# A change to a kernel

A Trainium2 kernel in raw Bass. Each change is traced through the code before it is run; then its result is given, and at the end why.

## The inputs

From the reference program:

~~~python
D_MODEL = 1024
BATCH = 1
SEQ = 512
DEPTH = 1
DEC_BATCH = 1
DEC_SEQ = 32
PAST_LEN = 512
CHUNK = 64
Q_BLOCK = 128
EPS = 1e-6
NEG = -1e30
H_A = 8
DK_A = 64
DV_A = 2 * DK_A
H_B = 8
DK_B = 64
DV_B = 64
N_BUCKETS = 32
MAX_DIST = 128
N_BRANCH = 2
N_KEYS = 128
N_EXPERTS = N_KEYS * N_KEYS
PEER_HEADS = 8
PEER_TOPK = 16
D_QUERY = 256
PEER_BLOCK = 256
QA_W = H_A * 2 * DK_A
KA_W = H_A * 2 * DK_A
VA_W = H_A * DV_A
QB_W = H_B * DK_B
KB_W = H_B * DK_B
VB_W = H_B * DV_B
F_W = H_B
G_W = N_BRANCH * D_MODEL
PROJ_WIDTH = QA_W + KA_W + VA_W + QB_W + KB_W + VB_W + F_W + G_W
kernel_name = "diff_fox_peer_streaming_encoder_step"
_drawn_inputs = setup_inputs
def setup_inputs(seed: int = 0) -> dict:
    key = jax.random.key(seed)
    ks = jax.random.split(key, 26)
    f32 = jnp.float32
    def nrm(k, shape, scale):
        return jax.random.normal(k, shape, f32) * scale
    return {
        "x_prompt": nrm(ks[0], (BATCH, SEQ, D_MODEL), 1.0),
        "x_sample": nrm(ks[1], (DEC_BATCH, DEC_SEQ, D_MODEL), 1.0),
        "cache_a_k": nrm(ks[2], (DEPTH, DEC_BATCH, PAST_LEN, H_A, 2, DK_A), 1.0),
        "cache_a_v": nrm(ks[3], (DEPTH, DEC_BATCH, PAST_LEN, H_A, DV_A), 1.0),
        "cache_b_k": nrm(ks[4], (DEPTH, DEC_BATCH, PAST_LEN, H_B, DK_B), 1.0),
        "cache_b_v": nrm(ks[5], (DEPTH, DEC_BATCH, PAST_LEN, H_B, DV_B), 1.0),
        "cache_b_logf": jax.nn.log_sigmoid(3.0 + nrm(ks[6], (DEPTH, DEC_BATCH, PAST_LEN, H_B), 0.5)),
        "rel_bias": nrm(ks[7], (N_BUCKETS, H_A), 0.5),
        "w_in": nrm(ks[8], (DEPTH, D_MODEL, PROJ_WIDTH), D_MODEL ** -0.5),
        "b_f": 3.0 + nrm(ks[9], (DEPTH, H_B), 0.5),
        "lam_q1": nrm(ks[10], (DEPTH, DK_A), 0.1),
        "lam_k1": nrm(ks[11], (DEPTH, DK_A), 0.1),
        "lam_q2": nrm(ks[12], (DEPTH, DK_A), 0.1),
        "lam_k2": nrm(ks[13], (DEPTH, DK_A), 0.1),
        "subln_g": 1.0 + nrm(ks[14], (DEPTH, DV_A), 0.05),
        "w_pa": nrm(ks[15], (DEPTH, VA_W, D_MODEL), VA_W ** -0.5),
        "w_pb": nrm(ks[16], (DEPTH, VB_W, D_MODEL), VB_W ** -0.5),
        "w_o": nrm(ks[17], (DEPTH, D_MODEL, D_MODEL), D_MODEL ** -0.5),
        "norm1_g": 1.0 + nrm(ks[18], (DEPTH, D_MODEL), 0.05),
        "norm2_g": 1.0 + nrm(ks[19], (DEPTH, D_MODEL), 0.05),
        "peer_wq": nrm(ks[20], (DEPTH, D_MODEL, PEER_HEADS * D_QUERY), D_MODEL ** -0.5),
        "peer_subkeys": nrm(ks[21], (DEPTH, PEER_HEADS, 2, N_KEYS, D_QUERY // 2), (D_QUERY // 2) ** -0.5),
        "peer_u": nrm(ks[22], (DEPTH, N_EXPERTS, D_MODEL), D_MODEL ** -0.5),
        "peer_v": nrm(ks[23], (DEPTH, N_EXPERTS, D_MODEL), PEER_HEADS ** -0.5),
        "final_g": 1.0 + nrm(ks[24], (D_MODEL,), 0.05),
    }
def setup_inputs(seed=0):
    import zlib
    import numpy as np
    out = dict(_drawn_inputs(seed))
    spreads = {}
    factors = {'cache_b_logf': 4.621, 'lam_q1': 6.36}
    for name, (base, spread) in spreads.items():
        noise = np.random.default_rng([zlib.crc32(name.encode()), seed]).standard_normal(out[name].shape)
        drawn = base * np.exp(spread * noise) if base else spread * noise
        out[name] = __import__('jax').numpy.asarray(drawn.astype(out[name].dtype))
    for name, factor in factors.items():
        out[name] = (out[name] * factor).astype(out[name].dtype)
    return out
~~~

## The kernel

This version passes the check below. Parts that the changes do not touch are left out, as marked.

~~~python
import math
from contextlib import ExitStack
import concourse.bass as bass
import numpy as np
from concourse import mybir
F32 = mybir.dt.float32
I32 = mybir.dt.int32
U32 = mybir.dt.uint32
ALU = mybir.AluOpType
ACT = mybir.ActivationFunctionType
AX = mybir.AxisListType
P = 128
D = 1024
KT = D // P
SEQ = 512
DEC = 32
PAST = 512
NTOK = SEQ + DEC
TILES = 5
HEADS = 8
# ... lines 21 to 29 left out
TOPK = 16
WIDE_ROWS = 4
PAIRS = WIDE_ROWS * TOPK + (TOPK - WIDE_ROWS) * WIDE_ROWS
SLOTS = HEADS * TOPK
N_KEYS = 128
PC = 16
CW = 256
WBUFS = 3
RING = 8
BLOCK = 4
HALF = BLOCK // 2
DIAGS = 9
STAGES = 3
# ... lines 43 to 47 left out
SPLIT = (1,)
TOPS = [(t, half) for t in range(TILES) for half in range(2 if t in SPLIT or t == JOINT else 1)]
# ... lines 50 to 70 left out
ZSTAGES = 4
# ... lines 72 to 74 left out
def rows_of(t):
    return P if t < TILES - 1 else DEC
# ... lines 77 to 90 left out
PACKS = 4
S_NORM, S_TURN = 1 + PACKS + 1, 2 + PACKS + 1
# ... lines 93 to 97 left out
def weight_items(event):
    what, i, p = event
    if what == "project":
# ... lines 101 to 110 left out
def weight_of(event):
    what, i, p = event
    if what == "project":
# ... lines 114 to 118 left out
    if i == JOINT or what == "sample":
        return 1.0
    if i == 1 and (YPROJ <= p < NORM_X or QPROJ <= p < SCORE):
        return 5.0 if p < OPROJ else 3.5 if p < NORM_X else 3.0
    if i == 1 and ATTEND <= p < NORM_O:
        return 4.4
    if p == 0:
        return 4.0
# ... lines 127 to 133 stand in the diff
def wait_of(p):
    if ATTEND <= p < NORM_O or p >= TOP:
        return 5.0 if p < TOP else 4.0
    return 3.0 if p in (NORM_O, TURN_O, NORM_X, TURN_X) else 1.0
def spread(todo, cost, turns):
    total, done, n, out = sum(map(cost, todo)), 0.0, 0, []
# ... lines 140 to 147 left out
def make_plan():
    plan = [("norm_h", 0, 0), ("turn_h", 0, 0), ("lambdas", 0, 0)]
    for i in range(HEADS):
        plan += [("project", 0, GROUP_ITEMS[i]), ("toeplitz", i, 0)]
    behind = {0: [("bias", 0, 0)], 1: [("norm_h", 1, 0), ("load_x", 2, 0)], 6: [("turn_h", 1, 0), ("mask", 0, 0)]}
    for n, i in enumerate(GROUP_ITEMS[HEADS:]):
        plan += [("project", 0, i)] + behind.get(n, [])
    gates, queries, keys = ([("project", g, i) for i in items]
# ... lines 156 to 167 left out
    for t in range(JOINT):
        ahead = [("project", 1, i) for i in KEY_ITEMS[EARLY:]] if t == 0 else []
        if t == 1:
            ahead = [("project", KEPT_Q, i) for i in QUERY_ITEMS] + [("project", KEPT, i) for i in GATE_ITEMS]
        ahead += [("front", t + 1, p) for p in range(YPROJ)]
        if t + 1 == JOINT:
            ahead += [("sample", TILES - 1, p) for p in range(S_TURN + 1)]
        ahead += [("front", t + 1, p) for p in range(YPROJ, PIECES)]
        late = OPENING if t else 0
        parts = [[]] * late + spread(ahead, weight_of, SLOTS // HALF - FINISHED - late)
        if t == 0:
            plan.append(parts[0].pop(0))
        for b in range(SLOTS // HALF):
# ... lines 181 to 186 left out
            if t in SPLIT and b in LATE_AT[t]:
                plan.append(("late_top", t, LATE_AT[t].index(b)))
    for b in range(SLOTS // HALF):
# ... lines 190 to 194 left out
        if 26 <= b < 26 + 3 * 11 and b % 3 == 2:
            plan.append(("sample_top", TILES - 1, (b - 26) // 3))
        if b == 6:
            plan.append(("pack", TILES - 1, 0))
    for b in range(SLOTS // 4 // HALF):
        plan.append(("experts", TILES - 1, b))
        if b == CLOSED:
            plan.append(("finish", JOINT, 0))
    return plan + [("finish", TILES - 1, 0)]
# ... lines 204 to 213 left out
UNITS, SAVES, SAVED_BY = {}, {}, []
_n = 0
for _what, _g, _i in PLAN:
    if _what == "project":
# ... lines 218 to 222 left out
def landed_counts():
    count, out = [0] * WBUFS, []
    for n, _ in enumerate(WEIGHTS):
        count[n % WBUFS] += 16
        out.append(count[n % WBUFS])
    return out
LANDED = landed_counts()
def beside():
    out, stage, at = {}, "attend", None
    last = max(n for n, event in enumerate(PLAN) if event[0] == "front")
    for n, (what, i, p) in enumerate(PLAN):
        if what == "experts":
            at = (i, p)
            out[at] = "opening" if i and p < OPENING else stage if n < last else "nothing"
# ... lines 237 to 243 stand in the diff
                stage = "turn"
            out[at] = stage
# ... lines 246 to 257 stand in the diff
ADDERS = adder_counts()
def maker_counts():
    counts, out, stage = {"scalar": 0, "vector": 0}, [], beside()
    for s, (adder, n) in enumerate(ADDERS):
        who = "scalar" if stage[s // SLOTS, s % SLOTS // HALF] == "route" else "vector"
        counts[who] += adder == "tensor"
        out.append((who, counts[who]))
    return out
MAKERS = maker_counts()
def v_adds(who, s):
    return max([count for name, count in ADDERS[:s] if name == who], default=0)
# ... lines 269 to 387 left out
def build(nc, d):
    with ExitStack() as ctx:
        def sb(name, shape, dt=F32):
            return ctx.enter_context(nc.sbuf_tensor(name, shape, dt))
        def sem(name):
            return ctx.enter_context(nc.semaphore(name))
# ... lines 394 to 405 left out
        xb = sb("xb", [P, 2, D])
        spread_g = sb("spread_g", [P, 2, P])
        ident = sb("ident", [P, P])
# ... lines 409 to 419 left out
        vsum = sb("vsum", [P, D])
# ... lines 421 to 424 left out
        stage = sb("stage", [P, STAGES, BLOCK], I32)
# ... lines 426 to 435 left out
        sstat = sb("sstat", [P, 16])
# ... lines 437 to 443 left out
        most = max(cols_of_group(g) for g in range(len(GROUPS)))
# ... lines 445 to 460 left out
        xs = va[xs_rows, TILES - 1, :]
        xbs = qT[xs_rows, 0:D]
        tops = {(JOINT, half): JointTop(F, half) for half in range(2)}
        tops[TILES - 1, 0] = SampleTop(F, qT[:, D:D + 4 * P])
# ... lines 465 to 476 left out
        acc = psum("acc", 1024)
        w_landed = [sem(f"w_landed{i}") for i in range(WBUFS)]
        w_used = sem("w_used")
        x_landed = [sem(f"x_landed{t}") for t in range(TILES)]
# ... lines 481 to 549 left out
        row_landed = [sem(f"row_landed{r}") for r in range(RING)]
        seeded = sem("seeded")
        dotted = sem("dotted")
        gelued = sem("gelued")
        coef_set = sem("coef_set")
        gel_weighed = sem("gel_weighed")
        diag_scaled = sem("diag_scaled")
        v_added = sem("v_added")
        v_added_dve = sem("v_added_dve")
# ... lines 559 to 565 stand in the diff
        logf_saved = sem("logf_saved")
        skew = nc.dram_tensor("skew", (HEADS, P * (REL + 1)), F32, kind="Internal").ap()
        zt_all = [nc.dram_tensor(f"zt{t}", (P, 28, rows_of(t)), F32, kind="Internal").ap() for t in (0, TILES - 1)]
        zt_mid = nc.dram_tensor("zt_mid", (TILES - 2, P, 28, P), F32, kind="Internal").ap()
        h_kept = nc.dram_tensor("h_kept", (P, KT, n2), F32, kind="Internal").ap()
        zt_joint = nc.dram_tensor("zt_joint", (P, 16, WIDE), F32, kind="Internal").ap()
        zt = [zt_all[0]] + [zt_mid[t] for t in range(TILES - 2)] + [zt_all[1]]
# ... lines 573 to 589 left out
        def banks(t):
            return ps + ([acc[:, 0:512], acc[:, 512:1024]] if t == 0 else pz)
# ... lines 592 to 615 left out
        def slots_of(t):
            return SLOTS if t < 4 else SLOTS // 4
        @block.sync
        def _(sp):
# ... lines 620 to 639 left out
            def load_cache():
# ... lines 641 to 644 left out
                load_q(sp, TILES - 1)
# ... lines 646 to 648 left out
            ahead_of_kept = PLAN[:PLAN.index(("project", KEPT_Q, QUERY_ITEMS[0]))]
# ... lines 650 to 653 left out
            for n, (kind, piece) in enumerate(WEIGHTS):
# ... lines 655 to 660 left out
                if n == WBUFS:
                    sp.dma_start(va[64:96, TILES - 1, :], d["norm2_g"].broadcast_to([32, D])).then_inc(rows_landed, 16)
                    sp.dma_start(va[96:128, TILES - 1, :], d["final_g"].rearrange("(o n) -> o n", o=1).broadcast_to([32, D])
# ... lines 664 to 675 left out
        def _(pool):
            nc.gpsimd.memset(ident[:, :], 0.0).then_inc(zeroed, 1)
# ... lines 678 to 695 left out
            def gather(k, a, slot, waits):
                for who, value in waits:
                    pool.wait_ge(who, value)
                if waits:
                    pool.sem_inc(slot_free, 1)
# ... lines 701 to 703 left out
                ).then_inc(row_landed[slot], 16)
            def experts(t, b, h):
# ... lines 706 to 714 left out
                if h == 0:
                    if q >= STAGES:
                        pool.wait_ge(dotted, s0 - BLOCK * (STAGES - 1))
# ... lines 718 to 720 left out
                for k in range(HALF * h, HALF * h + HALF):
                    s = s0 + k
                    waits = []
                    if s >= RING:
                        who, count = ADDERS[s - RING]
                        waits = [(dotted, s - RING + 1), (adders[who], count)]
                    gather(k, a, s % RING, waits)
# ... lines 728 to 731 left out
        def _(act):
            steps = [0]
            def step(ins):
                steps[0] += 1
                ins.then_inc(act_step, 1)
                act.wait_ge(act_step, steps[0])
# ... lines 738 to 742 left out
            def rms_root_(rows, a, b):
                norms[0] += 1
                act.wait_ge(ssq_mean, norms[0])
                nc.scalar.activation(sstat[rows, a:b], sst[rows, a:b], ACT.Sqrt).then_inc(rms_root, 1)
# ... lines 747 to 784 left out
            def keep_h(_, __):
                act.wait_ge(h_stored, 8 * TILES)
# ... lines 787 to 790 left out
            def project(g, i):
# ... lines 792 to 799 left out
                for m, unit in enumerate(units_of(g, i)):
                    z = UNITS[g, i] + m
                    bank = pz[z % 2]
# ... lines 803 to 818 left out
                    else:
# ... lines 820 to 824 left out
                        else:
                            b, turn = (SAVES[g, i] + m) % ZSTAGES, (SAVES[g, i] + m) // ZSTAGES
# ... lines 827 to 834 left out
                    if kind in z_first:
# ... lines 836 to 844 left out
                        else:
                            act.dma_start(zt_mid[1:3, :, k0, :].rearrange("t p q -> p t q"),
                                          dst[:, 0, 0:2 * P].rearrange("p (t q) -> p t q", q=P)).then_inc(z_saved[b], 16)
                            act.dma_start(zt[TILES - 1][:, k0, :], dst[:, 0, 2 * P:n]).then_inc(z_saved[b], 16)
# ... lines 849 to 855 left out
            def attend(t, s):
# ... lines 857 to 871 left out
            def sample(p):
# ... lines 873 to 903 left out
            def turn_o(t, j):
                nq = rows_of(t)
                bank = po if j == 1 else pt
                act.wait_ge(o_turned, 3 * t + j + 1)
                src = bank[:, 0:4 * nq].rearrange("p (k q) -> p k q", k=4)
# ... lines 909 to 913 left out
            def front(t, p):
# ... lines 915 to 920 left out
                elif ATTEND <= p < NORM_O:
                    attend(t, p - ATTEND)
# ... lines 923 to 925 left out
                elif p == TURN_O:
# ... lines 927 to 932 left out
                    act.dma_start(xb[0:nq, t % 2, :], x_rows(t)).then_inc(xres_landed, 16)
                    turn_o(t, 1)
                    turn_o(t, 2)
                elif p == NORM_X:
# ... lines 937 to 939 left out
                    rms_sum(xb[0:nq, t % 2, :], x2[0:nq, :], slice(0, nq), 0)
# ... lines 941 to 945 left out
                elif p == TURN_X:
                    for half, bank in enumerate((pt, po)):
                        act.wait_ge(xb_turned, 2 * t + half + 1)
                        nc.scalar.activation(fa(t).xbT[:, 4 * half:4 * half + 4, 0:nq],
                                             bank[:, 0:4 * nq].rearrange("p (k q) -> p k q", k=4), ACT.Copy
# ... lines 951 to 960 left out
                elif p == SCORE:
# ... lines 962 to 967 left out
                    if t == JOINT:
                        act.wait_ge(sc_mm, 4 * t + 5)
                        nc.scalar.activation(tops[TILES - 1, 0].sc, pt[:, 0:512].rearrange("p (k q) -> p k q", k=4), ACT.Copy
# ... lines 971 to 974 left out
            def pack_sample():
                t = TILES - 1
                act.wait_ge(xb_ready, t + 1)
                act.wait_ge(y_saved, 16 * (t - 1))
                for q in range(4):
                    act.dma_start(xb[DEC * q:DEC * q + DEC, t % 2, :], xbs).then_inc(packed, 16)
# ... lines 981 to 984 left out
            def sample_top(i):
                if i == 10:
                    a = tops[TILES - 1, 0]
                    act.wait_ge(g_shift, turn_of(TILES - 1) + 1)
                    nc.scalar.activation(a.gex, a.gsh, ACT.Exp).then_inc(g_exp, 1)
            def gelu(slot, count):
                act.wait_ge(dotted, count)
                nc.scalar.activation(gel[:, slot:slot + 1], dots[:, slot:slot + 1], ACT.Gelu).then_inc(gelued, 1)
            def make_diag(t, s):
                slot, j, n = s % RING, s % SLOTS, ADDERS[s][1]
                made = MAKERS[s][1]
                act.wait_ge(gelued, s + 1)
                nc.scalar.activation(gelw[:, slot:slot + 1], gel[:, slot:slot + 1], ACT.Copy,
                                     scale=gw[:, t % 2, j:j + 1]).then_inc(gel_weighed, 1)
                if n > DIAGS:
                    act.wait_ge(v_added, n - DIAGS)
                act.wait_ge(gel_weighed, made)
                nc.scalar.activation(diag[:, (n - 1) % DIAGS, :], ident[:, :], ACT.Copy,
                                     scale=gelw[:, slot:slot + 1]).then_inc(diag_scaled, 1)
            def experts(t, b, h):
                s0 = SLOTS * t + BLOCK * b + HALF * h
                for s in range(s0, s0 + HALF):
                    gelu(s % RING, s + 1)
                for s in range(s0, s0 + HALF):
                    if ADDERS[s][0] == "tensor" and MAKERS[s][0] == "scalar":
# ... lines 1010 to 1020 stand in the diff
            load_x(1, 0)
            act_stages = {"toeplitz": toeplitz, "bias": load_bias, "lambdas": lambdas, "load_x": load_x, "norm_h": norm_h, "turn_h": turn_h, "project": project, "front": front, "keep_h": keep_h, "load_h": load_h, "late_top": late_top}
            for what, t, p in PLAN:
                if what == "experts":
                    experts(t, p // 2, p % 2)
                elif what in act_stages:
                    act_stages[what](t, p)
                elif what == "sample":
                    sample(p)
# ... lines 1030 to 1037 left out
            act.wait_ge(y_saved, 16 * TILES)
        @block.tensor
        def _(pe):
# ... lines 1041 to 1047 left out
            def spread_row(nq, row):
                for c, bank in enumerate((pt, po)):
                    last = nc.tensor.matmul(bank[0:nq, 0:512], spread_g[64:128, row, 0:nq],
                                            va[64:128, TILES - 1, c * 512:(c + 1) * 512], start=True, stop=True)
# ... lines 1052 to 1060 left out
            def turn_h(t, _):
# ... lines 1062 to 1068 left out
                for half, bank in enumerate((pt, po)):
                    for k in range(4):
                        f = 4 * half + k
                        last = nc.tensor.transpose(bank[:, k * r:(k + 1) * r], xin[0:r, t % 2, f * P:(f + 1) * P],
                                                   ident[0:r, 0:r])
                    last.then_inc(h_turned, 1)
            def project(g, i):
# ... lines 1076 to 1085 left out
                for m, unit in enumerate(units_of(g, i)):
                    z = UNITS[g, i] + m
                    bank = pz[z % 2]
                    if z >= 2:
                        pe.wait_ge(z_stored, z - 1)
                    for j, x in enumerate(unit):
                        if g > 1:
# ... lines 1093 to 1097 left out
                            for src, cols, to in parts:
                                for k in range(KT):
                                    last = nc.tensor.matmul(bank[:, to], wb[:, k, x * P:(x + 1) * P], src[:, k, cols],
                                                            start=(k == 0), stop=(k == KT - 1))
                            continue
                        for k in range(KT):
                            if kind in ("va", "vb"):
                                r = rows_of(x)
                                out, left, right = bank[0:r, j * CW:(j + 1) * CW], hT[g][:, k, h_cols(x)], wb[:, k, :]
                            else:
                                w = 16 if kind == "f" else P
                                left = wb.rearrange("p k c -> p (k c)")[:, 16 * k:16 * k + 16] if kind == "f" else wb[:, k, x * P:x * P + w]
                                out, right = bank[0:w, j * n:(j + 1) * n], hT[g][:, k, :]
# ... lines 1111 to 1113 left out
                pe.sem_inc(w_used, 1)
            def attend(t, step_):
                nq, nk = rows_of(t), keys_of(t)
                cols = slice(0, nq)
                if step_ == 0:
                    if t:
                        pe.wait_ge(sc_stored, 4 * t)
                    pe.wait_ge(z_stored, UNITS[group_of(t) if t < 2 else KEPT, CHUNKS])
                    pe.wait_ge(h_stored, 8 * 2)
                    pe.wait_ge(bias_ready, 1)
# ... lines 1124 to 1130 stand in the diff
                    for n in pair:
                        h, m = (n // 2, n % 2) if n < 16 else ((n - 16) // 2, n % 2)
                        half = slice(64 * m, 64 * m + 64)
                        q, kk = (q_of(t)[:, 0:8, :], kaT) if n < 16 else (q_of(t)[:, 8:12, :], kbT)
                        nc.tensor.matmul(score_bank(t, n)[0:nq, 0:nk], q[half, h, cols], kk[half, h, 0:nk],
                                         start=True, stop=False)
# ... lines 1137 to 1144 left out
                def add_bias(n):
                    s = score_bank(t, n)
                    h = n // 2
                    if n < 16:
                        if t == 0:
                            last = nc.tensor.matmul(s[0:nq, 0:P], ident[0:nq, 0:nq], bias[0:nq, h, P:2 * P],
                                                    start=False, stop=True)
                        else:
                            last = nc.tensor.matmul(s[0:nq, nk - 2 * P:nk], ident[0:nq, 0:nq], bias[0:nq, h, :],
                                                    start=False, stop=True)
                    else:
                        last = nc.tensor.matmul(s[0:nq, nk - nq:nk], ident[:, 0:nq], causal[:, 0:nq],
# ... lines 1157 to 1159 left out
                def turn(u):
# ... lines 1161 to 1168 left out
                    for j in tiles:
                        last = nc.tensor.transpose(pt[:, j * nq:(j + 1) * nq], p[0:nq, j * P:(j + 1) * P],
                                                   ident[0:nq, 0:nq])
# ... lines 1172 to 1192 left out
                if before:
                    turn(before[0])
                if todo:
                    biases(todo)
                if len(before) > 1:
                    turn(before[1])
                for i in range(len(before)):
                    pv(before[i], i == 1)
            def sample(p):
                t = TILES - 1
                q = q_of(t)
                eye = ident[0:DEC, 0:DEC]
# ... lines 1205 to 1223 left out
                def biases(step_):
                    at = [(i, slice(DEC * i, DEC * i + DEC)) for i in range(4)]
                    if step_ < 2:
                        for m in range(2):
                            s = sample_bank(m)
                            for i, rows in at:
                                h = 4 * step_ + i
                                nc.tensor.matmul(s[rows, PAST - P:PAST], eye, bias[0:DEC, h, 0:P], start=False, stop=True)
                            for i, rows in at:
# ... lines 1233 to 1250 left out
                def turn(u):
# ... lines 1252 to 1263 left out
                    nc.tensor.transpose(sample_tail(u)[0:DEC, 3 * P:4 * P], src[:, PAST:NTOK], ident[:, :]).then_inc(turned, 1)
# ... lines 1265 to 1302 left out
            def front(t, p):
# ... lines 1304 to 1314 left out
                elif YPROJ <= p < OPROJ:
# ... lines 1316 to 1329 left out
                    pe.sem_inc(w_used, 1)
# ... lines 1331 to 1338 left out
                    pe.sem_inc(w_used, 1)
                elif OPROJ <= p < NORM_X:
# ... lines 1341 to 1353 left out
                    pe.sem_inc(w_used, 1)
                elif p == NORM_X:
                    if t == 0:
                        pe.wait_ge(h_stored, 8 * TILES)
                    pe.wait_ge(rows_landed, 32)
                    spread_row(nq, 0).then_inc(g2_spread, 1)
                elif p == TURN_X:
                    pe.wait_ge(xb_ready, t + (2 if t == JOINT else 1))
                    for half, bank in enumerate((pt, po)):
                        for k in range(4):
                            f = 4 * half + k
                            last = nc.tensor.transpose(bank[:, k * nq:(k + 1) * nq],
                                                       xb[0:nq, t % 2, f * P:(f + 1) * P], ident[0:nq, 0:nq])
                        last.then_inc(xb_turned, 1)
                    if t == JOINT:
                        for f in range(KT):
                            last = nc.tensor.transpose(banks(t)[0][:, f * DEC:(f + 1) * DEC], xbs[:, f * P:(f + 1) * P],
                                                       ident[xs_rows, xs_rows])
                        last.then_inc(xb_turned, 1)
                elif QPROJ <= p < SCORE:
# ... lines 1374 to 1386 left out
                    pe.sem_inc(w_used, 1)
                elif p == SCORE:
# ... lines 1389 to 1403 left out
                    pe.sem_inc(w_used, 1)
            def seed(t):
                nq = rows_of(t)
                if t:
                    pe.wait_ge(acc_read, t)
                else:
                    pe.wait_ge(sc_stored, 4)
                rows, row = (xs_rows, xs) if t > JOINT else (slice(0, P), x2[:, :])
                for c in range(2):
                    last = nc.tensor.matmul(acc[0:nq, c * 512:(c + 1) * 512], ident[rows, rows],
# ... lines 1414 to 1448 stand in the diff
            for what, t, p in PLAN:
                if what in ("experts", "finish") and held and not (what == "finish" and t < TILES - 1):
                    experts(*held)
                    held = None
                if what == "experts":
                    if t == 0 and p == 0:
                        seed(0)
                    held = (t, p // 2, p % 2)
                elif what == "finish" and t < TILES - 1:
                    seed(t + 1)
                elif what == "sample":
# ... lines 1460 to 1462 left out
                    sample(p)
# ... lines 1464 to 1469 left out
        def _(dve):
            steps = [0]
            def step(ins):
                steps[0] += 1
                ins.then_inc(dve_step, 1)
                dve.wait_ge(dve_step, steps[0])
            norms = [0]
            sums = [0]
            def rms_mean(rows, a, b, width, from_act=True):
# ... lines 1479 to 1481 left out
                nc.vector.tensor_scalar(sst[rows, a:b], sst[rows, a:b], 1.0 / width, EPS, ALU.mult, ALU.add
                                        ).then_inc(ssq_mean, 1)
            def rms_invert(rows, a, b):
                norms[0] += 1
                dve.wait_ge(rms_root, norms[0])
                r, t = sstat[rows, a:b], newton[rows, 0:b - a]
                step(nc.vector.reciprocal(r, r))
                step(nc.vector.tensor_tensor(t, r, r, ALU.mult))
                step(nc.vector.tensor_tensor(t, t, sst[rows, a:b], ALU.mult))
                step(nc.vector.tensor_scalar(t, t, -0.5, 1.5, ALU.mult, ALU.add))
                step(nc.vector.tensor_tensor(r, r, t, ALU.mult))
            neglam = lams[:, 5:6]
            def lambdas(_, __):
# ... lines 1495 to 1498 left out
                for j in range(2):
                    a = lamw[:, 2 * j * DKA:(2 * j + 1) * DKA]
                    nc.vector.tensor_tensor_reduce(out=a, in0=a, in1=lamw[:, (2 * j + 1) * DKA:(2 * j + 2) * DKA],
                                                   scale=1.0, scalar=0.0, op0=ALU.mult, op1=ALU.add,
# ... lines 1503 to 1506 left out
                step(nc.vector.tensor_scalar(colsub[:, :], colsub[:, :], 1.0 - LAMBDA_INIT, None, ALU.mult))
# ... lines 1508 to 1510 left out
            def decay_operands(n, src, k0, nq, q0, c0):
                for r in (0, 32):
                    step(nc.vector.tensor_scalar(ckey[r:r + 16, k0:k0 + n], src, decay[:, 0:1], decay[:, 1:2],
                                                 ALU.mult, ALU.add))
                step(nc.vector.tensor_scalar(cqry[:, c0:c0 + nq], src[:, q0:q0 + nq], decay[:, 2:3], decay[:, 3:4],
                                             ALU.mult, ALU.add))
            def norm_h(t, _):
                rms_mean(slice(0, rows_of(t)), t, t + 1, D)
            def turn_h(t, _):
                r = rows_of(t)
                rms_invert(slice(0, r), t, t + 1)
                nc.vector.tensor_scalar(xin[0:r, t % 2, :], xin[0:r, t % 2, :], sstat[0:r, t:t + 1], None, ALU.mult
                                        ).then_inc(x_normed, 1)
            def project(g, i):
                if g < len(GROUPS) and i == (KEY_ITEMS[1] if g else 1):
# ... lines 1526 to 1537 left out
                    step(nc.vector.tensor_tensor_scan(cscan_g[:, 0:prompt], ones_g[:, 0:prompt], flog_g[:, 0:prompt],
                                                      carry[:, 0:1] if g else 0.0, ALU.mult, ALU.add))
                    step(nc.vector.tensor_copy(carry[:, :], cscan_g[:, prompt - 1:prompt]))
                    decay_operands(prompt, cscan_g[:, 0:prompt], c0, prompt, 0, c0)
            def open_attention(t):
                nq = rows_of(t)
                if t == TILES - 1:
# ... lines 1545 to 1549 left out
                    step(nc.vector.tensor_tensor_scan(a.cscan, a.ones16, a.flog, 0.0, ALU.mult, ALU.add))
# ... lines 1551 to 1553 left out
                for odd in range(2):
                    cq = cqry[:, tile_cols(t)].rearrange("p (o q) -> p o q", o=1).broadcast_to([16, HEADS // 2, nq])
                    pick = decay[:, 4 + 4 * odd:8 + 4 * odd].rearrange("p (h o) -> p h o", o=1).broadcast_to([16, HEADS // 2, nq])
                    nc.vector.tensor_tensor(foxq[32 * odd:32 * odd + 16, :, 0:nq], cq, pick, ALU.mult).then_inc(foxq_ready, 1)
            def attend(t, s, waiting):
# ... lines 1559 to 1575 left out
                for i, u in enumerate(STEPS[s - 2] if s >= 2 else ()):
# ... lines 1577 to 1580 left out
                    nc.vector.tensor_scalar(dst, po[0:nq, DVB * i:DVB * i + dv], rinv[0:nq, r:r + 1],
                                            None, ALU.mult).then_inc(o_stored, 1)
# ... lines 1583 to 1589 left out
            def sample(p):
# ... lines 1591 to 1605 left out
                if u in (1, 2):
                    w = u - 1
                    dve.wait_ge(pv_done, 16 * t + w + 1)
                    nc.vector.tensor_scalar(joint.oaS[:, P * w:P * w + P], po[:, 0:DVA], rinv[:, 2 * w:2 * w + 1], None,
                                            ALU.mult).then_inc(o_stored, 1)
# ... lines 1611 to 1626 left out
                elif p == S_TURN:
                    rms_invert(slice(0, P), 0, 2)
                    oa_h = joint.oaS.rearrange("p (h e) -> p h e", h=2)
                    nc.vector.tensor_tensor(oa_h, oa_h, sstat[:, 0:2].rearrange("p (h o) -> p h o", o=1)
                                            .broadcast_to([P, 2, DVA]), ALU.mult).then_inc(oa_normed, 1)
# ... lines 1632 to 1643 left out
            def add_x(t, c):
                nq = rows_of(t)
                dve.wait_ge(o_mm, 4 * t + c + 1)
                cc = slice(c * CW, (c + 1) * CW)
# ... lines 1648 to 1667 left out
            def top(t, i, half=0):
                par = t % 2
                a, turn = tops[t, half], turn_of(t, half)
# ... lines 1671 to 1727 left out
                else:
# ... lines 1729 to 1732 left out
                    dve.wait_ge(g_exp, turn + 1)
                    gexp, part = a.gex, slice(sums_at, sums_at + heads)
                    step(nc.vector.tensor_reduce(sst[:, part], gexp, AX.X, ALU.add))
                    step(nc.vector.reciprocal(sstat[:, part], sst[:, part]))
                    nc.vector.tensor_tensor(gw[:, par, here].rearrange("p (h s) -> p h s", h=heads), gexp,
                                            sstat[:, part].rearrange("p (h o) -> p h o", o=1)
                                            .broadcast_to([P, heads, TOPK]), ALU.mult).then_inc(route_ready, 1)
            def front(t, p, waiting=None):
                nq = rows_of(t)
                if ATTEND <= p < NORM_O:
                    attend(t, p - ATTEND, waiting)
                elif p == NORM_O:
                    dve.wait_ge(o_stored, 16 * t + 16)
                    step(nc.vector.tensor_tensor(fa(t).sq[0:nq, :], fa(t).oa[0:nq, :], fa(t).oa[0:nq, :], ALU.mult))
# ... lines 1747 to 1749 left out
                elif p == TURN_O:
                    rms_invert(slice(0, nq), 0, 8)
                    oa_h = fa(t).oa[0:nq, :].rearrange("p (h e) -> p h e", h=HEADS)
                    nc.vector.tensor_tensor(oa_h, oa_h, sstat[0:nq, 0:8].rearrange("p (h o) -> p h o", o=1)
                                            .broadcast_to([nq, HEADS, DVA]), ALU.mult).then_inc(oa_normed, 1)
# ... lines 1755 to 1764 left out
                elif p == TURN_X:
# ... lines 1766 to 1770 left out
                    for c, bank in enumerate((pt, po)):
                        cc = slice(c * 512, (c + 1) * 512)
                        last = nc.vector.scalar_tensor_tensor(xb[0:nq, t % 2, cc], x2[0:nq, cc], sstat[0:nq, 0:1],
                                                              bank[0:nq, 0:512], ALU.mult, ALU.mult)
                    last.then_inc(xb_ready, 1)
                    if t == JOINT:
                        for c, bank in enumerate((pt, po)):
                            cc = slice(c * 512, (c + 1) * 512)
                            last = nc.vector.scalar_tensor_tensor(xbs[:, cc], xs[:, cc], sstat[xs_rows, 1:2],
                                                                  bank[xs_rows, 0:512], ALU.mult, ALU.mult)
# ... lines 1781 to 1783 left out
            def dot(t, slot, landed):
                dve.wait_ge(row_landed[slot], landed)
                u = ring[:, slot, 0:D]
                nc.vector.tensor_tensor_reduce(out=u, in0=u, in1=xb[:, t % 2, :], scale=1.0, scalar=0.0,
                                               op0=ALU.mult, op1=ALU.add, accum_out=dots[:, slot:slot + 1]
                                               ).then_inc(dotted, 1)
            def weigh(t, slot, parity, g, gelus, adds):
                nq = rows_of(t)
                if adds is not None:
                    dve.wait_ge(v_added, adds)
                dve.wait_ge(gelued, gelus)
                pick = ident if t < TILES - 1 else sel32
                nc.vector.tensor_scalar(diag[:, parity, 0:nq], pick[:, 0:nq], gel[:, slot:slot + 1], g,
                                        ALU.mult, ALU.mult).then_inc(coef_set, 1)
            def add_v(t, slot, turn, g, gelus, coefs, adds):
                dve.wait_ge(gelued, gelus)
                c = coefd[:, turn:turn + 1]
                nc.vector.tensor_scalar(c, gel[:, slot:slot + 1], g, None, ALU.mult).then_inc(coefd_set, 1)
                dve.wait_ge(coefd_set, coefs)
                v = ring[:, slot, D:2 * D]
                if adds is None:
                    if t:
                        dve.wait_ge(summed, t)
                    last = nc.vector.tensor_scalar(vsum[:, :], v, c, None, ALU.mult)
                else:
                    dve.wait_ge(v_added_dve, adds)
                    last = nc.vector.scalar_tensor_tensor(vsum[:, :], v, c, vsum[:, :], ALU.mult, ALU.add)
                last.then_inc(v_added_dve, 1)
            def dots_of(t, b, h):
                for k in range(HALF * h, HALF * h + HALF):
                    s = SLOTS * t + BLOCK * b + k
                    dot(t, s % RING, 16 * (s // RING + 1))
            def weights(t, b, h):
                for k in range(HALF * h, HALF * h + HALF):
                    s = SLOTS * t + BLOCK * b + k
                    who, n = ADDERS[s]
                    weight = gw[:, t % 2, BLOCK * b + k:BLOCK * b + k + 1]
                    if who == "tensor" and MAKERS[s][0] == "vector":
                        weigh(t, s % RING, (n - 1) % DIAGS, weight, s + 1, n - DIAGS if n > DIAGS else None)
                    elif who == "vector":
                        add_v(t, s % RING, n % STAGES, weight, s + 1, n, None if n == v_adds("vector", SLOTS * t) + 1 else n - 1)
            def experts(t, b, h):
                if b == SLOTS // BLOCK // 2 and h == 0 and (t, 1) in TOPS:
                    dve.wait_ge(route_ready, turn_of(t, 1) + 1)
                if b == 0 and h == 0:
                    dve.wait_ge(route_ready, turn_of(t) + 1)
                    if t == TILES - 1:
                        dve.wait_ge(packed, 16 * 4)
                dots_of(t, b, h)
            def finish(t):
                nq = rows_of(t)
# ... lines 1835 to 1848 stand in the diff
                if what == "experts":
                    experts(t, p // 2, p % 2)
                    waiting = (t, p // 2, p % 2)
                    coming = PLAN[n + 1]
                    if coming[0] != "front" or not ATTEND <= coming[2] < NORM_O:
                        weights(*waiting)
# ... lines 1855 to 1858 left out
                elif what == "sample":
                    sample(p)
# ... lines 1861 to 1911 left out
~~~

## The check

Each version is built for the chip and then run in the instruction-level simulator with its race detector on. The run must end, and the outputs must be finite and agree with the reference within bounds. A version can fail by a data race, a semaphore race, a deadlock, NaN or inf, wrong values, a read of memory that it has not written, or a refusal by the build. The simulator fills memory that was never written with NaN and refuses most reads of bytes that still belong to an earlier tile.

## Change 1, to the kernel above

~~~diff
--- before.py
+++ after.py
@@ -127,7 +127,7 @@
     if ATTEND <= p < NORM_O:
         return 5.0
     if p >= TOP:
-        return 4.0 if i in SPLIT else 6.0
+        return 4.0 if i in SPLIT else 8.5
     if OPROJ <= p < NORM_X or QPROJ <= p < SCORE:
         return 1.8
     return 4.0 if p in (NORM_O, TURN_O, NORM_X, TURN_X) else 3.5
@@ -237,7 +237,7 @@
         elif at and what == "project":
             out[at] = stage = "project"
         elif at and what == "sample":
-            out[at] = stage = "turn" if p >= S_NORM else "sample"
+            out[at] = stage = "turn" if p >= S_NORM else "attend"
         elif at and what == "front":
             stage = "attend" if p < NORM_O else "route" if p >= TOP else "project"
             if p in (NORM_O, TURN_O, NORM_X, TURN_X):
@@ -246,12 +246,13 @@
             if p == PIECES - 1:
                 stage = "nothing"
     return out
-ON_VECTOR = {"sample": (0, 1, 3, 4, 6), "project": (0, 1, 2, 3, 4, 5, 6, 7), "attend": (1, 3, 6), "route": (), "turn": (), "nothing": (1, 4, 6),
+ON_VECTOR = {"project": (0, 1, 2, 3, 4, 5, 6, 7), "attend": (1, 3, 6), "route": (), "turn": (), "nothing": (1, 4, 6),
              "opening": (0, 1, 2, 3, 4, 5, 6, 7)}
+ROWS = SLOTS * (TILES - 1) + SLOTS // 4
 def adder_counts():
     counts, out, stage = {"tensor": 0, "vector": 0}, [], beside()
-    for s in range(SLOTS * (TILES - 1) + SLOTS // 4):
-        who = "vector" if s % 8 in ON_VECTOR[stage[s // SLOTS, s % SLOTS // HALF]] else "tensor"
+    for s in range(ROWS):
+        who = "vector" if s % 8 in ON_VECTOR[stage[s // SLOTS, s % SLOTS // HALF]] and s < ROWS - HALF else "tensor"
         counts[who] += 1
         out.append((who, counts[who]))
     return out
@@ -559,7 +560,6 @@
         coefd_set = sem("coefd_set")
         adders = {"tensor": v_added, "vector": v_added_dve}
         acc_read = sem("acc_read")
-        y_ready = sem("y_ready")
         summed = sem("summed")
         y_saved = sem("y_saved")
         kv_saved = sem("kv_saved")
@@ -1010,11 +1010,13 @@
                         make_diag(t, s)
             def finish(t):
                 nq = rows_of(t)
+                if t == TILES - 1:
+                    step(nc.scalar.activation(sstat[0:nq, 15:16], ident[0:nq, 0:1], ACT.Sqrt))
                 act.wait_ge(summed, t + 1)
                 act.wait_ge(dotted, SLOTS * t + slots_of(t))
                 rms_sum(xb[0:nq, t % 2, :], acc[0:nq, :], slice(0, nq), 8)
                 rms_root_(slice(0, nq), 8, 9)
-                act.wait_ge(y_ready, t + 1)
+                act.wait_ge(acc_read, t + 1)
                 out = d["o_y"][P * t:P * t + nq, :]
                 act.dma_start(out, xb[0:nq, t % 2, :]).then_inc(y_saved, 16)
             load_x(0, 0)
@@ -1124,7 +1126,7 @@
                     pe.wait_ge(q_landed, 16 * (t + 1))
                     pe.wait_ge(foxq_ready, 2 * t + 2)
                     if t >= 2:
-                        pe.wait_ge(y_ready, t - 1)
+                        pe.wait_ge(acc_read, t - 1)
                 def scores(pair):
                     if pair[-1] >= 4:
                         pe.wait_ge(exped, 24 * t + pair[-1] - 3)
@@ -1414,35 +1416,42 @@
                                             row[:, c * 512:(c + 1) * 512], start=True, stop=False,
                                             skip_group_check=True)
                 last.then_inc(seeded, 1)
-            def add_v(t, slot, parity, maker, count):
+            def add_v(t, slot, parity, maker, count, ends=False):
                 nq = rows_of(t)
                 pe.wait_ge(diag_scaled if maker == "scalar" else coef_set, count)
                 for c in range(2):
                     last = nc.tensor.matmul(acc[0:nq, c * 512:(c + 1) * 512], diag[:, parity, 0:nq],
                                             ring[:, slot, D + c * 512:D + (c + 1) * 512],
-                                            start=False, stop=False, skip_group_check=True)
+                                            start=False, stop=ends, skip_group_check=True)
                 last.then_inc(v_added, 1)
+                if ends:
+                    pe.wait_ge(v_added, count)
+                    pe.sem_inc(summed, 1)
             def close(t):
                 nq = rows_of(t)
                 pick = ident if t < TILES - 1 else sel32
                 pe.wait_ge(v_added_dve, v_adds("vector", SLOTS * t + slots_of(t)))
                 for c in range(2):
                     last = nc.tensor.matmul(acc[0:nq, c * 512:(c + 1) * 512], pick[:, 0:nq],
-                                            vsum[:, c * 512:(c + 1) * 512], start=False, stop=True,
+                                            vsum[:, c * 512:(c + 1) * 512], start=False, stop=t < TILES - 1,
                                             skip_group_check=True)
-                last.then_inc(summed, 1)
+                if t < TILES - 1:
+                    last.then_inc(summed, 1)
                 coming = min(t + 1, JOINT)
                 pe.wait_ge(xbT_stored, 2 * coming + 2)
                 if coming == JOINT:
                     pe.wait_ge(sc_stored, 4 * JOINT + 5)
                 spread_row(nq, 1).then_inc(gf_spread, 1)
             def experts(t, b, h):
+                ends = b == slots_of(t) // BLOCK - 1 and h
+                if ends and t == TILES - 1:
+                    close(t)
                 for k in range(HALF * h, HALF * h + HALF):
                     s = SLOTS * t + BLOCK * b + k
                     who, n = ADDERS[s]
                     if who == "tensor":
-                        add_v(t, s % RING, (n - 1) % DIAGS, *MAKERS[s])
-                if b == slots_of(t) // BLOCK - 1 and h:
+                        add_v(t, s % RING, (n - 1) % DIAGS, *MAKERS[s], ends=s == ROWS - 1)
+                if ends and t < TILES - 1:
                     close(t)
             pe_stages = {"toeplitz": toeplitz, "turn_h": turn_h, "project": project, "front": front}
             held = None
@@ -1835,14 +1844,12 @@
                 rms_mean(slice(0, nq), 8, 9, D)
                 rms_invert(slice(0, nq), 8, 9)
                 dve.wait_ge(summed, t + 1)
-                nc.vector.tensor_scalar(xb[0:nq, t % 2, :], acc[0:nq, :], sstat[0:nq, 8:9], None, ALU.mult
-                                        ).then_inc(acc_read, 1)
-                dve.wait_ge(acc_read, t + 1)
                 dve.wait_ge(gf_spread, t + 1)
                 for c, bank in enumerate((pt, po)):
                     cc = slice(c * 512, (c + 1) * 512)
-                    last = nc.vector.tensor_tensor(xb[0:nq, t % 2, cc], xb[0:nq, t % 2, cc], bank[0:nq, 0:512], ALU.mult)
-                last.then_inc(y_ready, 1)
+                    last = nc.vector.scalar_tensor_tensor(xb[0:nq, t % 2, cc], acc[0:nq, cc], sstat[0:nq, 8:9],
+                                                          bank[0:nq, 0:512], ALU.mult, ALU.mult)
+                last.then_inc(acc_read, 1)
             dve_stages = {"lambdas": lambdas, "mask": mask_bias, "norm_h": norm_h, "turn_h": turn_h, "project": project}
             waiting = None
             for n, (what, t, p) in enumerate(PLAN):
~~~

### Trace

1. The hunks, in order.
- `weight_of`: the `p >= TOP` weight for tiles outside `SPLIT` goes from 6.0 to 8.5. Only `PLAN` and what is derived from it move.
- `beside`: sample pieces before `S_NORM` now carry stage "attend".
- `ON_VECTOR`: the key "sample" goes. `ROWS` is new, and the last `HALF` slots are forced to "tensor".
- Semaphore `y_ready` is removed. `acc_read` replaces it in ACT `finish`, PE `attend` and DVE `finish`.
- ACT `finish`, last tile: a Sqrt step writes `sstat[0:nq, 15:16]` from `ident`.
- PE `add_v`: new argument `ends`, used for `stop`, for a wait on `v_added` and for `pe.sem_inc(summed, 1)`.
- PE `close`: on the last tile no stop and no `summed`. PE `experts` calls it before the last pair.
- DVE `finish`: a `tensor_scalar` and two `tensor_tensor` become two `scalar_tensor_tensor` reading `acc` and `pt`/`po`.

2. The counts. `ROWS` = 128*4 + 32 = 544, the same range as before. The last slots are s = 542 and 543, residues 6 and 7. Under "nothing" (1, 4, 6), slot 542 was a vector row and is now a tensor row; 543 stays tensor. The last vector row is s = 540 (residue 4). Could a lookup still ask for "sample"? The printed assignments to `stage` now give "turn" or "attend" for a sample event, so every printed stage has a key.

3. The plan weight. Does 8.5 break an order? `spread` takes the cost and emits the same `todo`; each engine walks the same `PLAN`. Its body and some consumers are left out, so landing positions cannot be formed. Nothing printed turns this into a fault.

4. The early `close` on the last tile. `slots_of(4)` = 32, 32 // 4 = 8 blocks, so `ends` is true at b = 7, h = 1, holding s = 542 and 543. `close(4)` first waits `v_added_dve` for `v_adds("vector", 544)`, which is the count of s = 540. DVE does that row in b = 7, h = 0, and it needs the gelu of 540 and its gathered row. No part of it waits for the matmuls of 542 or 543, so there is no cycle. `vsum` is complete because no vector row follows. The accumulation order changes, not the sum: s = 542 and 543 are added after `vsum` with start=False.

5. The waits of the removed `y_ready`. For tile t, `acc_read` now rises once, on the second `scalar_tensor_tensor`, after both halves have read `acc` and `pt`/`po` and written `xb`. VectorE is strict FIFO per the Trainium skill, and the old `y_ready` sat on the same kind of last instruction. `seed(t+1)` waits `acc_read` >= t+1, PE `attend(t)` waits t-1, and the ACT store waits t+1: each now covers the later event. Does `seed` waiting longer make a cycle? DVE needs `gf_spread` t+1, which PE issues in `close(t)` before `seed(t+1)`. It closes there.

6. The added Sqrt step. It writes column 15 of `sstat` at t = 4. The statistics of `finish` are in 8:9. Routing sums may use column 15 through `sums_at`, whose line is left out, but DVE finished that routing before the dots of tile 4, and ACT waited `dotted` for those in `gelu`. `ident` was long since filled. The step waits its own `act_step`. No hazard results.

7. The new end of `add_v`. The call is `add_v(t, s % RING, (n - 1) % DIAGS, *MAKERS[s], ends=s == ROWS - 1)`. So `count` is `MAKERS[s][1]`, the number of diagonals made by that maker, which is the right threshold for `coef_set` or `diag_scaled`. The new line is `pe.wait_ge(v_added, count)`. What does `v_added` reach after this matmul? It rises once per tensor row whichever engine made the diagonal, so its final value is n = `ADDERS[543][1]`.

8. Are count and n equal? `maker_counts` gives "scalar" the rows with stage "route" and "vector" the others. `ON_VECTOR["route"]` is empty, so every route row is a tensor row made by ACT. Stage "route" is set by front pieces with `p >= TOP`, which the plan spreads beside the experts. For s = 543 the plan is past the last front event, so its stage is "nothing" and its maker "vector". Hence count = n minus S, where S is the number of scalar-made rows. As an illustration, with S = 100 the wait is met when `v_added` is 100 below its end. Even S = 2 lets it pass before the last matmuls complete.

9. What then orders `summed`? After the wait comes `pe.sem_inc(summed, 1)`, a sequencer instruction. By the Trainium skill's PSUM page, such an increment fires once earlier instructions are dispatched, not when they complete; it calls a trailing increment no completion signal. The old code had `last.then_inc(summed, 1)` on the matmul itself. So `summed` can reach 5 while `acc[0:32, 0:1024]` is still being written by the pair for s = 543.

10. Does another wait cover the reader? ACT `finish(4)` waits `summed` >= 5 and `dotted` >= 544, then `rms_sum` reads `acc[0:nq, :]`. `dotted` comes from DVE and says nothing of the matmuls of 542 and 543. ACT's earlier waits on `v_added` come from `make_diag` with n - DIAGS, short of the end. DVE reads `acc` after `rms_root`, which follows ACT, and after `gf_spread`, which PE raised in the early `close`, before those matmuls. Neither waits for the final `v_added`. The write by PE and the read by ACT in the same banks are unordered.

11. DVE `finish` operands. `scalar_tensor_tensor` now takes in0 = `acc[0:nq, cc]` and in1 = `bank[0:nq, 0:512]`, both PSUM. The Trainium skill's PSUM page allows at most one PSUM tensor input on VectorE: the second is read as zeros on trn2, with no error reported. On the chip every output row would be multiplied by zero, for all five tiles. The old form read `acc` into `xb` first and so had one PSUM input per instruction. This is a second real fault: silently wrong values, or a refusal if the builder checks it, which nothing printed decides.

12. Weighing. Two faults stand. The zeroed operand would show in the comparison after the run, unless a build check catches it sooner. The unordered pair of step 10 follows from printed counts: the wait uses the maker's count on a semaphore that counts all tensor rows, so `summed` does not cover the last matmuls. The race detector would meet it during the run, before outputs are compared. The forecast is a data race on `acc` between the last PE accumulation and the ACT square sum of tile 4, with a build refusal of the two PSUM inputs as the main alternative.

Verdict before the run: it fails with a data race (chance of passing: 10 in 100).

### Result

The version was refused by the build.

~~~text
AssertionError: scalar_tensor_tensor: in0 and in1 cannot both be in PSUM; an instruction reads at most one non-scalar input from PSUM (copy one to SBUF first)
  line 1908, in kernel: build(nc, d)
  line 1478, in build: @block.vector
  line 1875, in _: finish(t)
  line 1850, in finish: last = nc.vector.scalar_tensor_tensor(xb[0:nq, t % 2, cc], acc[0:nq, cc], sstat[0:nq, 8:9],
~~~

## Trying a fix

Step 11 found it: `finish` at line 1850 gives `scalar_tensor_tensor` in0 `acc` and in1 `bank`, both PSUM. `acc` must first reach `xb` under a completed step. Steps 7 to 10's short `v_added` threshold also needs the tensor-row total, `ADDERS[ROWS - 1][1]`. `acc_read` stays last.

~~~diff
--- before.py
+++ after.py
@@ -1426,5 +1426,5 @@
                 last.then_inc(v_added, 1)
                 if ends:
-                    pe.wait_ge(v_added, count)
+                    pe.wait_ge(v_added, ADDERS[ROWS - 1][1])
                     pe.sem_inc(summed, 1)
             def close(t):
@@ -1845,9 +1845,9 @@
                 rms_invert(slice(0, nq), 8, 9)
                 dve.wait_ge(summed, t + 1)
+                step(nc.vector.tensor_scalar(xb[0:nq, t % 2, :], acc[0:nq, :], sstat[0:nq, 8:9], None, ALU.mult))
                 dve.wait_ge(gf_spread, t + 1)
                 for c, bank in enumerate((pt, po)):
                     cc = slice(c * 512, (c + 1) * 512)
-                    last = nc.vector.scalar_tensor_tensor(xb[0:nq, t % 2, cc], acc[0:nq, cc], sstat[0:nq, 8:9],
-                                                          bank[0:nq, 0:512], ALU.mult, ALU.mult)
+                    last = nc.vector.tensor_tensor(xb[0:nq, t % 2, cc], xb[0:nq, t % 2, cc], bank[0:nq, 0:512], ALU.mult)
                 last.then_inc(acc_read, 1)
             dve_stages = {"lambdas": lambdas, "mask": mask_bias, "norm_h": norm_h, "turn_h": turn_h, "project": project}
~~~

Each VectorE instruction in `finish` now has one PSUM input, and `dve_step` orders the write of `xb` before its rereading. `acc_read` still follows every read of both banks. The corrected wait makes `summed` follow the last matmuls without a cycle. The remaining risk is a fault of the moved plan or the early `close`, whose left-out neighbours the refused build never exercised; it is moderate. Chance of passing: 84 in 100.

The patched version passed the check.

The run confirms that the build accepts the patched version and that it ends in the simulator with outputs within bounds; it was not run on a chip. The patch cures the refusal and gives up the fused form. "`acc` must first reach `xb`" is too strong: copying `bank` there instead would serve. "Each VectorE instruction in `finish` now has one PSUM input" should read at most one: those of `rms_mean` and `rms_invert` have none. No run tested the `v_added` hunk alone.

## Why change 1 failed

The rule that decides is the builder's own, and the Trainium skill's page on PSUM gives the same limit for VectorE: at most one tensor input from PSUM. Before the change a `tensor_scalar` moved the scaled sum into SBUF, and each `tensor_tensor` then read a single PSUM operand beside it. The assertion fires while the vector block is traced, so no simulation starts.

On a chip. The build refuses this version, so no program exists and nothing reaches a chip.

The trace in hindsight. Step 11 stated the rule and rightly left open whether the builder checks it. Step 12 then ranked the race first as met during the run. That ranking went wrong: each version is built before it is run, so any refusal by the build precedes every simulated event. The two PSUM operands are certain on every schedule and could be read off the call.

Steps 7 to 10 named a second fault, the threshold of the wait before `pe.sem_inc(summed, 1)`. Whether the detector would report it is not known, since no run had it without the refusal. The patched version waits there for the count of all tensor rows.

To carry over. When a change adds, merges or re-sources a VectorE instruction, list the memory of each tensor input of the new form first; a pointer scalar does not count. Two PSUM tensor inputs in a `scalar_tensor_tensor` are refused at build time, ahead of any race in the same diff.
